# A change to a kernel

A Trainium2 kernel in raw Bass. Each change is traced through the code before it is run; then its result is given, and at the end why.

## The inputs

From the reference program:

~~~python
D_MODEL = 2048
BATCH = 1
SEQ = 256
DEPTH = 2
N_MEM = 256
MEM_HEADS = 4
MEM_HEAD_DIM = 128
MEM_WIDTH = MEM_HEADS * MEM_HEAD_DIM
MIX_WIDTH = D_MODEL
TOKEN_WIDTH = MIX_WIDTH - MEM_WIDTH
POOL_GROUPS = 4
POOL_WINDOWS = (2, 4, 8, 16)
POOL_GROUP_DIM = TOKEN_WIDTH // POOL_GROUPS
MLA_HEADS = 12
QK_NOPE_DIM = 128
QK_ROPE_DIM = 64
V_HEAD_DIM = 128
Q_LORA_RANK = 512
KV_LORA_RANK = 512
ROPE_THETA = 10000.0
Q_BLOCK = 128
MLA_SCALE = (QK_NOPE_DIM + QK_ROPE_DIM) ** -0.5
MLA_IN_WIDTH = Q_LORA_RANK + KV_LORA_RANK + QK_ROPE_DIM + MEM_WIDTH
MLA_OUT_WIDTH = MLA_HEADS * V_HEAD_DIM + MEM_WIDTH
D_FF = 5632
CONV_WIDTH = 3
N_POOL_LAYERS = (DEPTH + 1) // 2
N_MLA_LAYERS = DEPTH // 2
ALPHA = (2 * DEPTH) ** 0.25
BETA = (8 * DEPTH) ** -0.25
LN_EPS = 1e-5
RMS_EPS = 1e-6
kernel_name = "hybrid_pool_mla_memory_encoder"
~~~

The reference program's inputs, by name, type and shape:

~~~text
x: float32 [1, 256, 2048]
mem: float32 [1, 256, 2048]
positions: int32 [1, 256]
pool_w_in: float32 [1, 2048, 2048]
pool_group_w: float32 [1, 4, 384, 384]
pool_scale: float32 [1, 1536]
pool_w_out: float32 [1, 2048, 2048]
mla_w_in: float32 [1, 2048, 1600]
mla_q_norm_g: float32 [1, 512]
mla_kv_norm_g: float32 [1, 512]
mla_w_uq: float32 [1, 512, 2304]
mla_w_uk: float32 [1, 512, 1536]
mla_w_uv: float32 [1, 512, 1536]
mla_w_out: float32 [1, 2048, 2048]
mem_w_kv: float32 [2, 2048, 1024]
ln1_g: float32 [2, 2048]
ln1_b: float32 [2, 2048]
ln2_g: float32 [2, 2048]
ln2_b: float32 [2, 2048]
ffn_w_up: float32 [2, 2048, 11264]
ffn_conv_w: float32 [2, 3, 11264]
ffn_conv_b: float32 [2, 11264]
ffn_w_down: float32 [2, 5632, 2048]
~~~

## The kernel

This version passes the check below. Parts that the changes do not touch are left out, as marked.

~~~python
from contextlib import ExitStack
import concourse.bass as bass
from concourse import mybir
P = 128
F32 = mybir.dt.float32
F32R = mybir.dt.float32r
I32 = mybir.dt.int32
ALU = mybir.AluOpType
ACT = mybir.ActivationFunctionType
AX_X = mybir.AxisListType.X
RING = 4
UNIT = 1024
BANK = 512
HEAD = 128
ROPE = 64
WINDOWS = (2, 4, 8, 16)
PAD = 8
MAGIC = 1.5 * 2.0 ** 23
TWO_PI_PARTS = (6.28125, 1.9350051879882812e-03, 3.0199159819e-07)
class Steps:
    def __init__(self, engine, sem):
        self.engine, self.sem, self.n, self.turn = engine, sem, 0, 0
    def done(self, instruction):
        instruction.then_inc(self.sem, 1)
        self.n += 1
        return self.n
    def wait(self, n=None):
        self.engine.wait_ge(self.sem, (self.n if n is None else n) + self.turn)
    def loop(self, i, per_turn):
        self.first, self.per_turn = self.n, per_turn
        self.turn = i * per_turn
    def end_loop(self, turns):
        assert self.n - self.first == self.per_turn, (self.n - self.first, self.per_turn)
        self.turn = 0
        self.n = self.first + self.per_turn * turns
def encoder_trunk(nc, x, mem, positions, pool_w_in, pool_group_w, pool_scale, pool_w_out, mla_w_in,
                  mla_q_norm_g, mla_kv_norm_g, mla_w_uq, mla_w_uk, mla_w_uv, mla_w_out, mem_w_kv,
                  ln1_g, ln1_b, ln2_g, ln2_b, ffn_w_up, ffn_conv_w, ffn_conv_b, ffn_w_down, inv_freq, out):
    _, S, D = x.shape
    DEPTH = ffn_w_up.shape[0]
    FF = ffn_w_down.shape[1]
    KC = D // P
    FC = FF // P
    TB = S // P
    MEM_HEADS = mem_w_kv.shape[2] // (2 * HEAD)
    MLA_HEADS = mla_w_uk.shape[2] // HEAD
    QL = mla_w_uq.shape[1]
    LC = QL // P
    POOL_CH = D - MEM_HEADS * HEAD
    POOL_CHUNKS = POOL_CH // P
    GC = POOL_CHUNKS // len(WINDOWS)
    ALPHA = (2 * DEPTH) ** 0.25
    MEM_SCALE = HEAD ** -0.5
    MLA_SCALE = (HEAD + ROPE) ** -0.5
    assert (S, D, DEPTH, FC, MEM_HEADS, MLA_HEADS, LC) == (256, 2048, 2, 44, 4, 12, 4)
    UG = KC // 2
    DG = FC // 2
    FG = FC // 4
    U_IN0 = 2 * UG
    U_K = [0, U_IN0 + 4 * UG]
    U_GW = U_K[1] + UG
    U_OUT = [U_GW + 6, 0]
    U_V = [UG, U_OUT[0] + 4 * UG]
    U_UP = [U_V[1] + UG, 0]
    U_DOWN = [U_UP[0] + 2 * FG * UG, 0]
    U_IN1 = U_DOWN[0] + 4 * DG
    U_UQ = U_IN1 + 3 * UG + 2
    U_QR = U_UQ + 6
    U_UK = U_QR + 3
    U_UV = U_UK + 6
    U_OUT[1] = U_UV + 6
    U_UP[1] = U_OUT[1] + 4 * UG
    U_DOWN[1] = U_UP[1] + 2 * FG * UG
    U_END = U_DOWN[1] + 4 * DG
    G_IN0, G_GW, G_OUT0 = 2, 7, 10
    G_K, G_V = [0, 6], [1, G_OUT0 + 4]
# ... lines 77 to 79 left out
    G_UQ = G_IN1 + 4
    G_QR = G_UQ + 3
    G_UK = G_QR + 2
    G_UV = G_UK + 3
    G_OUT1 = G_UV + 3
    G_OUT = [G_OUT0, G_OUT1]
    G_UP = [G_UP0, G_OUT1 + 4]
    G_DOWN = [G_DOWN0, G_OUT1 + 4 + 2 * FG]
    H_K, H_IN0 = [0, 5], 1
    H_GW = H_K[1] + 1
    H_OUT = [H_GW + 3, 0]
    H_UP = [H_OUT[0] + 3, 0]
    H_DOWN = [H_UP[0] + 2 * FG, 0]
    H_IN1 = H_DOWN[0] + 3
    H_UQ = H_IN1 + 4
    H_QR = H_UQ + 3
    H_UK = H_QR + 2
# ... lines 97 to 99 left out
    kv_scratch = nc.dram_tensor("kv_scratch", (P, 8 * S), F32, kind="Internal").ap()
    with ExitStack() as ctx:
        def sb(name, shape, dt=F32):
            return ctx.enter_context(nc.sbuf_tensor(name, shape, dt))
        def sem(name):
            return ctx.enter_context(nc.semaphore(name))
# ... lines 106 to 109 left out
        KB = 1024
# ... lines 111 to 114 left out
        XY = base0
        AR = XY + KC * 2 * S * 4
        TR = AR + FC * 2 * S * 4
        assert nc.sbuf_base == TR + 3088 * 4, (nc.sbuf_base, TR)
        def at(name, shape, offset, dt=F32):
            return nc.alloc_sbuf_tensor_at(name, shape, dt, offset=offset)
# ... lines 121 to 176 left out
        ps = ctx.enter_context(nc.psum_tensor("ps", [P, 8, BANK], F32))
# ... lines 178 to 253 left out
        def bank_set(g):
            return (g % 2) * 4
        def first_cols(g, nb=4):
            return ps[:, bank_set(g):bank_set(g) + nb, 0:S]
        def second_cols(g, nb=4):
            return ps[:, bank_set(g):bank_set(g) + nb, S:2 * S]
        def stat_banks(k):
            b = bank_set(LN_AT[k][4]) + 2
            return b, b + 1
        def head_bank(l, kind, n):
            banks = ((4, 5, 6, 7, 0, 1, 2, 3), (2, 3, 0, 1, 4, 5, 6, 7))[l]
            return banks[{"scores": n % 3, "turned": 3 + n % 3, "out": 6 + n % 2}[kind]]
        def wide(t, n):
            return t.to_broadcast([P, n, S])
        LN_AT = [(0, 0, U_OUT[0], UG, G_OUT[0], H_OUT[0]), (0, 1, U_DOWN[0], DG, G_DOWN[0], H_DOWN[0]),
                 (1, 0, U_OUT[1], UG, G_OUT[1], H_OUT[1]), (1, 1, U_DOWN[1], DG, G_DOWN[1], H_DOWN[1])]
        OUT_TURN = POOL_CHUNKS // 2
        SINGLES = 4
        PIECES = [(c, 1) for c in range(SINGLES)] + [(c, 2) for c in range(SINGLES, KC, 2)]
        NP = len(PIECES)
        EARLY = 2
        U_NEXT = [U_V[1], U_IN1, U_UP[1], U_END]
        def pieces_in(j):
            return sum(c <= 2 * j + 1 for c, _ in PIECES)
        def splits_after(k, p):
            if k == 0:
                return min(U_NEXT[0] + RING + 2 + p, U_UP[0] + RING + 2)
            first_left = RING if p > 1 else RING - 1
            return U_NEXT[k] + max(first_left, min(PIECES[p][0] // 2, RING + 2 if k != 1 else KC))
        HEADS = [[("mem", h) for h in range(MEM_HEADS)],
                 [("mem", h) for h in range(MEM_HEADS)] + [("mla", h) for h in range(MLA_HEADS)]]
        HEAD0 = [0, MEM_HEADS]
        FIRST_STEPS, LAST_STEPS = range(2), [range(2, len(heads) + 3) for heads in HEADS]
        def y_chunk(l, n):
            kind, h = HEADS[l][n]
            return POOL_CHUNKS + h if kind == "mem" else h
        def n_loads(u):
            if U_QR <= u < U_QR + 3:
                return LC
            return 2 if U_GW <= u < U_GW + 6 or U_IN1 + 2 * UG <= u < U_IN1 + 2 * UG + 2 or U_UQ <= u < U_QR else 1
        def landed(u):
            return 16 * sum(n_loads(v) for v in range(u % RING, u + 1, RING))
        @block.sync
        def _(sp):
            def load(u, src, turn=0):
                s = u % RING
                if u >= RING:
                    sp.wait_ge(lo_ready, u - RING + 1 + turn)
                sp.dma_start(raw[:, s, :].rearrange("p (a b) -> p a b", a=2), src).then_inc(raw_landed[s], 16)
            def load_parts(u, parts):
                s = u % RING
                assert len(parts) == n_loads(u)
                sp.wait_ge(lo_ready, u - RING + 1)
                for cols, n, src in parts:
                    if cols is None:
                        dst = raw[:, s, :].rearrange("p (c w) -> p c w", c=8)[:, :, n * ROPE:(n + 1) * ROPE]
                    else:
                        dst = raw[:, s, cols].rearrange("p (a b) -> p a b", a=n)
                    sp.dma_start(dst, src).then_inc(raw_landed[s], 16)
            def rows(w):
                return w.rearrange("(c p) n -> p c n", p=P)
            def load_groups(u0, w, cols, n_units, first=0):
                for g, c in enumerate(cols):
                    for j in range(n_units):
                        r = 2 * ((j + first) % n_units)
                        load(u0 + g * n_units + j, rows(w)[:, r:r + 2, c:c + 512])
            def load_group_loop(u0, w, n_groups, n_units):
                with sp.Fori(0, n_groups // 2) as i:
                    for g in range(2):
                        for j in range(n_units):
                            load(u0 + g * n_units + j,
                                 rows(w)[:, 2 * j:2 * j + 2,
                                         bass.ds(i * 1024 + g * 512, 512)],
                                 i * (2 * n_units))
            for q in range(4):
                sp.dma_start(mem_rows[:, :, q * 512:(q + 1) * 512],
# ... lines 330 to 350 left out
            load_groups(U_IN0, pool_w_in[0], (POOL_CH, 0, 512, 1024), UG)
            load_groups(U_K[1], mem_w_kv[1], (0,), UG)
            for r in range(6):
                blocks = [divmod(2 * r + h, GC) for h in range(2)]
# ... lines 355 to 359 left out
            def load_ffn(l):
                with sp.Fori(0, FG) as i:
                    for h in range(2):
                        for j in range(UG):
                            load(U_UP[l] + h * UG + j,
                                 rows(ffn_w_up[l])[:, 2 * j:2 * j + 2, bass.ds(i * 512 + h * FF, 512)], i * (2 * UG))
                load_group_loop(U_DOWN[l], ffn_w_down[l], 4, DG)
# ... lines 367 to 385 left out
            load_groups(U_UK, mla_w_uk[0], (0, 512, 1024), 2)
            load_groups(U_UV, mla_w_uv[0], (0, 512, 1024), 2)
            load_groups(U_OUT[1], mla_w_out[0], (0, 512, 1024, 1536), UG, OUT_TURN)
            load_ffn(1)
# ... lines 390 to 394 left out
        def walk(eng, split):
            state = [0]
            def to(n):
                n = min(n, U_END)
                while state[0] < n:
                    u = state[0]
                    turns = (n - u) // RING
                    calm = all(landed(v + RING * (turns - 1)) - landed(v) == 16 * (turns - 1) for v in range(u, u + RING)) \
                        if turns > 1 else False
                    if turns > 1 and calm and u >= RING:
                        with eng.Fori(0, turns) as i:
                            for j in range(RING):
                                split(u + j, i * RING, i * 16)
                        state[0] += RING * turns
                    else:
                        split(u, 0, 0)
                        state[0] += 1
            def skip(n):
                state[0] = n
            return to, skip
        @block.scalar
        def _(act):
            step = Steps(act, act_step)
            def split(u, turn, turn16):
                s = u % RING
                act.wait_ge(raw_landed[s], landed(u) + turn16)
                if u >= RING:
                    act.wait_ge(units_done, u - RING + 1 + turn)
                act.activation(w_hi[:, s, :], raw[:, s, :], ACT.Copy).then_inc(hi_ready, 1)
            split_to, skip_to = walk(act, split)
            def half_out(e, g, dst, nb=4):
                split_to(e + RING)
                act.wait_ge(units_done, e)
                act.activation(dst, first_cols(g, nb), ACT.Copy).then_inc(halves, 1)
            for j in range(KC // 2):
                act.wait_ge(mem_turned, j + 1)
                act.activation(mem_hl[:, 2 * j:2 * j + 2, 0:S], ps[:, j, :].rearrange("p (a b) -> p a b", a=2),
                               ACT.Copy).then_inc(mem_hi, 1)
            split_to(RING)
            act.wait_ge(trig, 1)
            act.activation(sin_t[:, 0, :], angle[:], ACT.Sin).then_inc(trig_done, 1)
            act.wait_ge(trig, 2)
            act.activation(cos_t[:, 0, :], turns[:], ACT.Sin).then_inc(trig_done, 1)
            def memory_keys(l):
                half_out(U_K[l] + UG, G_K[l], kv_mem[l][:, 0, :].rearrange("p (a b) -> p a b", a=4))
            memory_keys(0)
            split_to(U_IN0 + RING)
            for j in range(KC // 2):
# ... lines 443 to 445 left out
                act.activation(xy[:, 2 * j:2 * j + 2, 0:S], bank, ACT.Copy).then_inc(x_hi, 1)
            def attention(l, steps):
                heads, h0 = HEADS[l], HEAD0[l]
                n = len(heads)
                for s in steps:
                    if s < n:
                        scale = MEM_SCALE if heads[s][0] == "mem" else MLA_SCALE
                        act.wait_ge(neg_max, h0 + s + 1)
                        if s >= 3:
                            act.wait_ge(probs_turned, h0 + s - 2)
                        for t in range(TB):
                            ins = act.activation(probs[l][s % 3][:, t, :], ps[:, head_bank(l, "scores", s), t * S:(t + 1) * S], ACT.Exp,
                                                 bias=soft[:, 1, 2 * s + t:2 * s + t + 1], scale=scale,
                                                 accum_out=soft[:, 2, 2 * s + t:2 * s + t + 1])
                        ins.then_inc(exps, 1)
                    if 2 <= s < n + 2:
                        h = s - 2
                        act.wait_ge(probs_turned, h0 + h + 1)
                        if h >= 2:
                            act.wait_ge(heads_out, h0 + h - 1)
                        act.activation(probs_t[l][h % 2][:].rearrange("p a b -> p (a b)"),
                                       ps[:, head_bank(l, "turned", h), :], ACT.Copy).then_inc(probs_t_ready, 1)
                    if s >= 3:
                        h = s - 3
                        act.wait_ge(heads_out, h0 + h + 1)
                        act.activation(xy[:, y_chunk(l, h), 0:S], ps[:, head_bank(l, "out", h), 0:S],
                                       ACT.Copy).then_inc(y_hi, 1)
            def layer_norm(k):
                l, which, u0, n_units, g0, _ = LN_AT[k]
                for g in range(3):
                    if g:
                        act.wait_ge(evacuated, g0 + g)
                    if g == 1:
                        split_to(u0 + 2 * n_units + 1)
                        act.wait_ge(stat_done, 3 * k + 1)
                        act.activation(shift[:], ps[:, stat_banks(k)[0], 0:S], ACT.Copy, scale=1.0 / 512) \
                            .then_inc(shift_ready, 1)
                    half_out(u0 + (g + 1) * n_units, g0 + g, first_half[k][:])
                    if g == 1:
                        for gg, dst in ((0, sum_dd[k]), (1, squares[k])):
                            split_to(u0 + 2 * n_units + RING + gg + 1)
                            act.wait_ge(shifted, 4 * k + gg + 1)
                            act.activation(dst[:], res[:, 4 * gg:4 * gg + 4, :], ACT.Square).then_inc(squared, 1)
                    if g == 2:
                        act.wait_ge(sq_used, 2 * k + 1)
                        act.wait_ge(evacuated, g0 + 3)
                        act.activation(squares[k][:], res[:, 8:12, :], ACT.Square).then_inc(squared, 1)
                step.wait()
                step.done(act.activation(sqrt_warm[:], eps[:], ACT.Sqrt))
                split_to(u0 + 4 * n_units + RING - 1)
                act.wait_ge(sq_used, 2 * k + 2)
                for h in range(2):
                    act.wait_ge(shifted, 4 * k + 3 + h)
                    act.activation(squares[k][:, 2 * h:2 * h + 2, :], res[:, 12 + 2 * h:14 + 2 * h, :],
                                   ACT.Square).then_inc(squared, 1)
                if k == 0:
                    split_to(U_NEXT[0] + RING + 1)
                act.wait_ge(var_ready, k + 1)
                act.activation(std[:], var[:], ACT.Sqrt, bias=eps[:, 0:1]).then_inc(std_ready, 1)
                if k == 0:
                    split_to(U_NEXT[0] + RING + 2)
                gain, bias = ln_col[:, 2 * which, l, :], ln_col[:, 2 * which + 1, l, :]
                def add_bias(p):
                    c = PIECES[p][0]
                    if k < 3:
                        act.wait_ge(x_ready, KC // 2 + NP * k + p + 1)
                    act.activation(res[:, c, :], res[:, c, :], ACT.Identity, bias=bias[:, c:c + 1]).then_inc(affine, 1)
                for p, (c0, n) in enumerate(PIECES):
                    if p == SINGLES and k < 3:
                        add_bias(p - 1)
                    act.wait_ge(normed, NP * k + p + 1)
                    if n == 2:
                        for c in range(c0, c0 + n):
                            ins = act.activation(res[:, c, :], res[:, c, :], ACT.Identity, scale=gain[:, c:c + 1],
                                                 bias=bias[:, c:c + 1])
                        ins.then_inc(affine, 1)
                        if k < 3:
                            act.wait_ge(affine, NP * k + p + 1)
                            act.activation(xy[:, c0:c0 + n, 0:S], res[:, c0:c0 + n, :], ACT.Copy).then_inc(x_hi, 1)
                    elif k == 3:
                        add_bias(p)
                    else:
                        act.activation(xy[:, c0, 0:S], res[:, c0, :], ACT.Identity, bias=bias[:, c0:c0 + 1]) \
                            .then_inc(x_hi, 1)
                        if p:
                            add_bias(p - 1)
                    split_to(splits_after(k, p))
            def ffn(l):
                u0 = U_UP[l]
                A = RING + 2
                split_to(u0 + A)
                act.wait_ge(pad_zero, l + 1)
                act.activation(silu_warm[:], eps[:], ACT.Silu)
                with act.Fori(0, FG) as i:
                    def ahead(a, b):
                        for j in range(a, b):
                            split(u0 + j, i * (2 * UG), i * (2 * UG // RING * 16))
                    ahead(A, UG + RING)
                    act.wait_ge(units_done, i * (2 * UG) + (u0 + UG))
                    act.activation(h_pad[:, :, 1:S + 1], first_cols(G_UP[l]), ACT.Copy).then_inc(halves, 1)
                    ahead(UG + RING, UG + A + 4)
                    act.wait_ge(conv_gate, i + (FG * l + 1))
                    act.activation(gate[:], gate[:], ACT.Silu).then_inc(silu_done, 1)
                    ahead(UG + A + 4, 2 * UG + RING)
                    act.wait_ge(units_done, i * (2 * UG) + (u0 + 2 * UG))
                    act.activation(h_pad[:, :, 1:S + 1], first_cols(G_UP[l] + 1), ACT.Copy).then_inc(halves, 1)
                    ahead(2 * UG + RING, 2 * UG + A)
                    act.wait_ge(product, i + (FG * l + 1))
                    act.wait_ge(kv_saved, 16)
                    act.activation(act_hl[:, bass.ds(i * 4, 4), 0:S], val[:], ACT.Copy).then_inc(act_hi, 1)
                skip_to(u0 + A + 2 * FG * UG)
            half_out(U_IN0 + UG, G_IN0, q_mem[0][:])
            act.wait_ge(pads_ready, 1)
            for g in range(3):
                half_out(U_IN0 + (2 + g) * UG, G_IN0 + 1 + g, u_pad[:, 4 * g:4 * g + 4, PAD:PAD + S])
            for k in range(len(WINDOWS)):
                if k == 3:
                    split_to(U_K[1] + 6 + RING)
                    attention(0, FIRST_STEPS)
                    memory_keys(1)
                    attention(0, LAST_STEPS[0])
                split_to(min(U_K[1] + RING + 3 * k, U_GW + RING))
                act.wait_ge(pool_diff, k + 1)
                act.activation(pooled[:, GC * k:GC * k + GC, 0:S], u_pad[:, GC * k:GC * k + GC, PAD:PAD + S],
                               ACT.Copy).then_inc(pool_hi, 1)
            for g in range(3):
                split_to(U_GW + 2 * (g + 1) + RING - 1)
                act.wait_ge(units_done, U_GW + 2 * (g + 1))
                if g == 2:
                    act.wait_ge(pool_y_ready, 1)
                for b in range(4):
                    ins = act.activation(y_pool[g % 2][:, b, :], ps[:, bank_set(G_GW + g) + b, 0:S], ACT.Copy,
                                         scale=misc_col[:, 4 * g + b:4 * g + b + 1])
# ... lines 579 to 603 left out
            def swap_halves(g, src, dst, quarters=range(4)):
                act.wait_ge(evacuated, g + 1)
                for q in quarters:
                    r, w = 32 * (q ^ 1), 32 * q
                    ins = act.activation(dst[w:w + 32, :, :], src[r:r + 32, :, :], ACT.Copy)
                ins.then_inc(swapped, 1)
            e = U_IN1
            latent_norm(0, e + UG, G_IN1, POOL_CHUNKS)
            latent_norm(1, e + 2 * UG, G_IN1 + 1, POOL_CHUNKS + LC)
            half_out(e + 2 * UG + 2, G_IN1 + 2, k_rope[:], 1)
            swap_halves(G_IN1 + 2, k_rope, k_swap)
            half_out(U_UQ, G_IN1 + 3, q_mem[1][:])
            for g in range(3):
                half_out(U_UQ + 2 * (g + 1), G_UQ + g, q_nope[:, 4 * g:4 * g + 4, :])
            half_out(U_QR + 2, G_QR, q_rope[:, 0:4, :])
            half_out(U_QR + 3, G_QR + 1, q_rope[:, 4:6, :], 2)
            for g in range(3):
                half_out(U_UK + 2 * (g + 1), G_UK + g, k_nope[:, 4 * g:4 * g + 4, :])
                if g < 2:
                    swap_halves(G_QR + 1, q_rope, q_swap, (2 * g, 2 * g + 1))
            split_to(U_UV + 4 + RING)
            attention(1, FIRST_STEPS)
            split_to(U_OUT[1] + RING)
            attention(1, LAST_STEPS[1])
            layer_norm(2)
            ffn(1)
            layer_norm(3)
            for j in range(KC // 2):
                act.wait_ge(final_turned, j + 1)
                act.activation(out_rows[:, :, 2 * j * P:(2 * j + 2) * P],
                               ps[:, j, :].rearrange("p (t b) -> p t b", t=2), ACT.Copy).then_inc(out_copied, 1)
        @block.vector
        def _(dve):
            step = Steps(dve, dve_step)
            def split(u, turn, turn16):
                s = u % RING
                dve.wait_ge(hi_ready, u + 1 + turn)
                dve.tensor_tensor(w_lo[:, s, :], raw[:, s, :], w_hi[:, s, :], ALU.subtract).then_inc(lo_ready, 1)
            split_to, skip_to = walk(dve, split)
            def add_half(e, g, h, dst, nb=4):
                split_to(e + RING)
                dve.wait_ge(halves, h + 1)
                dve.tensor_tensor(dst, dst, second_cols(g, nb), ALU.add).then_inc(evacuated, 1)
            def rows_out(e, g, dst):
                split_to(e + RING)
                dve.wait_ge(units_done, e)
                b = bank_set(g)
                dve.tensor_copy(dst, ps[:, b:b + TB, :]).then_inc(evacuated, 1)
            for j in range(KC // 2):
                dve.wait_ge(mem_hi, j + 1)
                dve.tensor_tensor(mem_hl[:, 2 * j:2 * j + 2, S:2 * S], ps[:, j, :].rearrange("p (a b) -> p a b", a=2),
                                  mem_hl[:, 2 * j:2 * j + 2, 0:S], ALU.subtract).then_inc(mem_ready, 1)
            split_to(RING)
            dve.wait_ge(pos_landed, 32)
            for q in range(4):
                step.done(dve.memset(sign[32 * q:32 * q + 32, :], -1.0 if q % 2 == 0 else 1.0))
            step.done(dve.tensor_copy(turns[:], pos_i[:]))
            step.wait()
            step.done(dve.tensor_scalar(angle[:], turns[:], freq[:, 0:1], None, ALU.mult))
# ... lines 663 to 678 left out
            def heads_of(t):
                return t.rearrange("p (a b) -> p a b", a=4)
            def memory_keys(l):
                add_half(U_K[l] + UG, G_K[l], H_K[l], heads_of(kv_mem[l][:, 0, :]))
            def memory_values(l):
                rows_out(U_V[l] + UG, G_V[l], kv_mem[l][:, 1, :].rearrange("p (a b) -> p a b", a=TB))
            memory_keys(0)
            memory_values(0)
            def x_lo(c, n, src):
                dve.tensor_tensor(xy[:, c:c + n, S:2 * S], src, xy[:, c:c + n, 0:S], ALU.subtract).then_inc(x_ready, 1)
# ... lines 689 to 697 left out
            dve.tensor_copy(misc_col[:], ps[:, 2, P:P + POOL_CHUNKS + 2 * LC]).then_inc(params_ready, 1)
            def attention(l, steps):
                heads, h0 = HEADS[l], HEAD0[l]
                n = len(heads)
                for s in steps:
                    if s < n:
                        scale = MEM_SCALE if heads[s][0] == "mem" else MLA_SCALE
                        c = slice(2 * s, 2 * s + TB)
                        dve.wait_ge(scores_ready, h0 + s + 1)
                        scores = ps[:, head_bank(l, "scores", s), :].rearrange("p (a b) -> p a b", a=TB)
                        step.done(dve.tensor_reduce(soft[:, 0, c], scores, AX_X, ALU.max))
                        step.wait()
                        dve.tensor_scalar(soft[:, 1, c], soft[:, 0, c], -scale, None, ALU.mult).then_inc(neg_max, 1)
                    if 1 <= s <= n:
                        c = slice(2 * (s - 1), 2 * (s - 1) + TB)
                        dve.wait_ge(exps, h0 + s)
                        step.done(dve.reciprocal(soft[:, 3, c], soft[:, 2, c]))
                        step.wait()
                        for t in range(TB):
                            i = 2 * (s - 1) + t
                            ins = dve.tensor_scalar(probs[l][(s - 1) % 3][:, t, :], probs[l][(s - 1) % 3][:, t, :],
                                                    soft[:, 3, i:i + 1], None, ALU.mult)
                        ins.then_inc(probs_ready, 1)
                    if s >= 3:
                        h = s - 3
                        dve.wait_ge(y_hi, h0 + h + 1)
                        y = xy[:, y_chunk(l, h), :]
                        dve.tensor_tensor(y[:, S:2 * S], ps[:, head_bank(l, "out", h), 0:S], y[:, 0:S], ALU.subtract) \
                            .then_inc(y_ready, 1)
            def layer_norm(k):
                l, which, u0, n_units, g0, h0 = LN_AT[k]
                def chunks(g):
                    return res[:, 4 * g:4 * g + 4, :]
                alpha = dict(scalar=ALPHA, op0=ALU.mult)
                shift4 = wide(shift[:].unsqueeze(1), 4)
                for g in range(3):
                    split_to(u0 + (g + 1) * n_units + RING)
                    dve.wait_ge(halves, h0 + g + 1)
                    if g < 2:
                        step.done(dve.scalar_tensor_tensor(out=chunks(g), in0=chunks(g), in1=second_cols(g0 + g),
                                                           op1=ALU.add, **alpha))
                    else:
                        step.done(dve.tensor_tensor(chunks(g), chunks(g), second_cols(g0 + g), ALU.add))
                    step.wait()
                    dve.tensor_tensor(chunks(g), chunks(g), first_half[k][:], ALU.add).then_inc(evacuated, 1)
                    dve.wait_ge(evacuated, g0 + g + 1)
                    if g == 0:
                        step.done(dve.tensor_tensor(fold_b[:], res[:, 0:2, :], res[:, 2:4, :], ALU.add))
                        step.wait()
                        dve.tensor_tensor(fold_a[:], fold_b[:, 0, :], fold_b[:, 1, :], ALU.add).then_inc(col_sum, 1)
                    if g == 1:
                        dve.wait_ge(shift_ready, k + 1)
                        for gg in range(2):
                            dve.tensor_tensor(chunks(gg), chunks(gg), shift4, ALU.subtract).then_inc(shifted, 1)
                        split_to(u0 + 2 * n_units + RING + 1)
                        for gg in (2, 3):
                            step.done(dve.scalar_tensor_tensor(out=chunks(gg), in0=chunks(gg), in1=shift4,
                                                               op1=ALU.subtract, **alpha))
                        split_to(u0 + 2 * n_units + RING + 2)
                        dve.wait_ge(shifted, 4 * k + 2)
                        step.done(dve.tensor_tensor(sum_d[k][:], chunks(0), chunks(1), ALU.add))
# ... lines 759 to 768 left out
                dve.tensor_tensor(sum_dd[k][:, 0, :], fold_b[:, 0, :], fold_b[:, 1, :], ALU.add) \
                    .then_inc(sums_ready, 1)
                e = u0 + 4 * n_units
                split_to(e + RING - 1)
                dve.wait_ge(units_done, e)
# ... lines 774 to 806 left out
                def normalise(p):
                    c0, n = PIECES[p]
                    if p >= EARLY:
                        dve.wait_ge(centred, (NP - EARLY) * k + p - EARLY + 1)
                    if n == 1:
                        ins = dve.scalar_tensor_tensor(out=res[:, c0, :], in0=res[:, c0, :],
                                                       scalar=gain[:, c0:c0 + 1], in1=rstd[:],
                                                       op0=ALU.mult, op1=ALU.mult)
                    else:
                        piece = res[:, c0:c0 + n, :]
                        ins = dve.tensor_tensor(piece, piece, wide(rstd[:].unsqueeze(1), n), ALU.mult)
                    ins.then_inc(normed, 1)
                def remainder(p):
                    if k == 3:
                        return
                    c0, n = PIECES[p]
                    dve.wait_ge(x_hi, KC // 2 + NP * k + p + 1)
                    if n == 1:
                        dve.scalar_tensor_tensor(out=xy[:, c0, S:2 * S], in0=res[:, c0, :],
                                                 scalar=bias[:, c0:c0 + 1], in1=xy[:, c0, 0:S],
                                                 op0=ALU.add, op1=ALU.subtract).then_inc(x_ready, 1)
                    else:
                        x_lo(c0, n, res[:, c0:c0 + n, :])
                    split_to(splits_after(k, p))
# ... lines 831 to 841 left out
            def ffn(l):
                u0 = U_UP[l]
                A = RING + 2
                split_to(u0 + A)
                dve.memset(h_pad[:, :, 0:1], 0.0)
                dve.memset(h_pad[:, :, S + 1:S + 2], 0.0).then_inc(pad_zero, 1)
                def convolve(dst, chunk, between=lambda: None):
                    def col(t, b):
                        return conv_col[:, l, t, bass.ds(chunk + b, 1)]
                    done = [step.done(dve.tensor_scalar(dst[:, b, :], h_pad[:, b, 1:S + 1], col(1, b), col(3, b),
                                                        ALU.mult, ALU.add)) for b in range(4)]
                    for t in (0, 2):
                        between()
                        for b in range(4):
                            step.wait(done[b])
                            done[b] = step.done(dve.scalar_tensor_tensor(
                                out=dst[:, b, :], in0=h_pad[:, b, t:t + S], scalar=col(t, b), in1=dst[:, b, :],
                                op0=ALU.mult, op1=ALU.add))
                with dve.Fori(0, FG) as i:
                    step.loop(i, 24)
                    at_ = [A]
                    def ahead(n):
                        for j in range(at_[0], n):
                            split(u0 + j, i * (2 * UG), 0)
                        at_[0] = n
                    def hidden(half):
                        g = G_UP[l] + half
                        dve.wait_ge(halves, i * 2 + (H_UP[l] + half + 1))
                        dve.tensor_tensor(h_pad[:, :, 1:S + 1], h_pad[:, :, 1:S + 1], second_cols(g), ALU.add) \
                            .then_inc(evacuated, 1)
                        dve.wait_ge(evacuated, i * 2 + (g + 1))
# ... lines 873 to 879 left out
                    convolve(val, i * 4 + FC, lambda: ahead(at_[0] + 1))
                    assert at_[0] == 2 * UG + A
                    dve.wait_ge(silu_done, i + (FG * l + 1))
                    step.wait()
                    dve.tensor_tensor(val[:], val[:], gate[:], ALU.mult).then_inc(product, 1)
                    dve.wait_ge(act_hi, i + (FG * l + 1))
                    a = act_hl[:, bass.ds(i * 4, 4), :]
                    dve.tensor_tensor(a[:, :, S:2 * S], val[:], a[:, :, 0:S], ALU.subtract).then_inc(act_ready, 1)
                step.end_loop(FG)
                skip_to(u0 + A + 2 * FG * UG)
            add_half(U_IN0 + UG, G_IN0, H_IN0, q_mem[0][:])
            for g in range(3):
                add_half(U_IN0 + (2 + g) * UG, G_IN0 + 1 + g, H_IN0 + 1 + g, u_pad[:, 4 * g:4 * g + 4, PAD:PAD + S])
            for k in range(len(WINDOWS)):
                if k == 3:
                    split_to(U_K[1] + 6 + RING)
                    attention(0, FIRST_STEPS)
                    memory_keys(1)
                    attention(0, LAST_STEPS[0])
                split_to(min(U_K[1] + RING + 3 * k, U_GW + RING))
                u = u_pad[:, GC * k:GC * k + GC, PAD:PAD + S]
                dve.wait_ge(windowed, k + 1)
                dve.tensor_tensor(u, win[(k + 1) % 2][:, :, PAD:PAD + S], u, ALU.subtract).then_inc(pool_diff, 1)
                dve.wait_ge(pool_hi, k + 1)
                p = pooled[:, GC * k:GC * k + GC, :]
                dve.tensor_tensor(p[:, :, S:2 * S], u, p[:, :, 0:S], ALU.subtract).then_inc(pooled_ready, 1)
            for g in range(3):
                split_to(U_GW + 2 * (g + 1) + RING - 1)
                dve.wait_ge(halves, H_GW + g + 1)
                yp = y_pool[g % 2]
                for b in range(4):
# ... lines 911 to 942 left out
            def rotate(n, t, swap, width):
                dve.wait_ge(swapped, (1, 3)[n - 1])
                step.done(dve.tensor_tensor(t[:], t[:], cos_t[:].to_broadcast([P, width, S]), ALU.mult))
                step.done(dve.tensor_tensor(swap[:], swap[:], sin_t[:].to_broadcast([P, width, S]), ALU.mult))
                step.wait()
                dve.tensor_tensor(t[:], t[:], swap[:], ALU.add).then_inc(rope_ready, 1)
            latent_norm(0, U_IN1 + UG, G_IN1, H_IN1)
            latent_norm(1, U_IN1 + 2 * UG, G_IN1 + 1, H_IN1 + 1)
            add_half(U_IN1 + 2 * UG + 2, G_IN1 + 2, H_IN1 + 2, k_rope[:], 1)
            dve.wait_ge(trig_done, 2)
            rotate(1, k_rope, k_swap, 1)
            add_half(U_UQ, G_IN1 + 3, H_IN1 + 3, q_mem[1][:])
            for g in range(3):
                add_half(U_UQ + 2 * (g + 1), G_UQ + g, H_UQ + g, q_nope[:, 4 * g:4 * g + 4, :])
            add_half(U_QR + 2, G_QR, H_QR, q_rope[:, 0:4, :])
            add_half(U_QR + 3, G_QR + 1, H_QR + 1, q_rope[:, 4:6, :], 2)
            for g in range(3):
                add_half(U_UK + 2 * (g + 1), G_UK + g, H_UK + g, k_nope[:, 4 * g:4 * g + 4, :])
            for g in range(3):
                rows_out(U_UV + 2 * (g + 1), G_UV + g, v_mla[:, :, 512 * g:512 * g + 512])
                if g == 0:
                    rotate(2, q_rope, q_swap, MLA_HEADS // 2)
                if g == 1:
                    attention(1, FIRST_STEPS)
            split_to(U_OUT[1] + RING)
            attention(1, LAST_STEPS[1])
            layer_norm(2)
            ffn(1)
            layer_norm(3)
        @block.gpsimd
        def _(pool):
            step = Steps(pool, pool_step)
            step.done(pool.memset(ident[:], 0.0))
            step.wait()
            step.done(pool.affine_select(out=ident[:], in_=ident[:], compare_op=ALU.not_equal, fill=1.0, base=0,
                                         pattern=[[-1, P]], channel_multiplier=1))
            step.wait()
            pool.memset(ones[:], 1.0).then_inc(consts_ready, 1)
# ... lines 981 to 1021 left out
        def _(pe):
            def multiply(u, g, rhs, chunks, nb=4, width=512, first=False, last=False, turn=0, narrow=False):
                s, b0 = u % RING, bank_set(g)
                pe.wait_ge(lo_ready, u + 1 + turn)
                for c in range(chunks):
                    x_hl = rhs(c)
                    end = last and c == chunks - 1
                    for b in range(nb):
                        at_ = c * width + b * P
                        hi, lo = w_hi[:, s, at_:at_ + P], w_lo[:, s, at_:at_ + P]
                        bank = ps[:, b0 + b, :]
                        if narrow:
                            pe.matmul(bank[:, 0:S], hi, x_hl[:, 0:S], start=first and c == 0, stop=False)
                            pe.matmul(bank[:, 0:S], hi, x_hl[:, S:2 * S], start=False, stop=False)
                            ins = pe.matmul(bank[:, 0:S], lo, x_hl[:, 0:S], start=False, stop=end)
                        elif end:
                            pe.matmul(bank[:, S:2 * S], lo, x_hl[:, 0:S], start=False, stop=False)
                            ins = pe.matmul(bank, hi, x_hl, start=False, stop=True)
                        else:
                            pe.matmul(bank, hi, x_hl, start=first and c == 0, stop=False)
                            ins = pe.matmul(bank[:, S:2 * S], lo, x_hl[:, 0:S], start=False, stop=False)
                ins.then_inc(units_done, 1)
# ... lines 1044 to 1056 left out
            def banks_free(g, turn=0):
                pe.wait_ge(evacuated, g - 1 + turn)
            def xy_chunk(j):
                return lambda c: xy[:, 2 * j + c, :]
            def column_sums(bank, src):
                return pe.matmul(ps[:, bank, 0:S], ones[:], src, start=True, stop=True)
            pe.wait_ge(consts_ready, 1)
            for j in range(KC // 2):
# ... lines 1065 to 1069 left out
                ins.then_inc(mem_turned, 1)
            def memory_group(u, g, kind, units=range(UG)):
                for j in units:
                    pe.wait_ge(mem_ready, j + 1)
                    (multiply, multiply_rows)[kind](u + j, g, lambda c: mem_hl[:, 2 * j + c, :], 2,
                                                    first=j == 0, last=j == UG - 1)
            for kind in range(2):
                pe.wait_ge(mem_ready, 4 * (kind + 1))
                memory_group((U_K, U_V)[kind][0], kind, kind)
            pe.wait_ge(evacuated, 1)
            pe.wait_ge(x_landed, 16)
# ... lines 1081 to 1099 left out
            def attention(l, steps):
                heads, h0 = HEADS[l], HEAD0[l]
                n = len(heads)
                kv = (kv_mem[0], kv_back)[l]
                for s in steps:
                    if s < n:
                        kind, h = heads[s]
                        if kind == "mla" and h == 0:
                            pe.wait_ge(rope_ready, 2)
                        if s >= 3:
                            pe.wait_ge(exps, h0 + s - 2)
                        q = q_mem[l][:, h, :] if kind == "mem" else q_nope[:, h, :]
                        k = kv[:, 0, h * S:(h + 1) * S] if kind == "mem" else k_nope[:, h, :]
                        for t in range(TB):
                            bank = ps[:, head_bank(l, "scores", s), t * S:(t + 1) * S]
                            rot = kind == "mla"
                            ins = pe.matmul(bank, q[:, t * P:(t + 1) * P], k, start=True, stop=not rot)
                            if rot:
                                r = ROPE * (h % 2)
                                ins = pe.matmul(bank, q_rope[r:r + ROPE, h // 2, t * P:(t + 1) * P],
                                                k_rope[r:r + ROPE, 0, :], start=False, stop=True)
                        ins.then_inc(scores_ready, 1)
                    if s == 2:
                        pe.wait_ge(evacuated, (G_GW, G_OUT[1])[l])
                    if 2 <= s < n + 2:
                        h = s - 2
                        pe.wait_ge(probs_ready, h0 + h + 1)
                        if h >= 3:
                            pe.wait_ge(probs_t_ready, h0 + h - 2)
                        for m in range(TB):
                            for t in range(TB):
                                ins = pe.transpose(ps[:, head_bank(l, "turned", h), m * S + t * P:m * S + (t + 1) * P],
                                                   probs[l][h % 3][:, t, m * P:(m + 1) * P], ident[:])
                        ins.then_inc(probs_turned, 1)
                    if s >= 3:
                        n_, (kind, h) = s - 3, heads[s - 3]
                        pe.wait_ge(probs_t_ready, h0 + n_ + 1)
                        if n_ >= 2:
                            pe.wait_ge(y_ready, h0 + n_ - 1)
                        for m in range(TB):
                            v = kv[:, 1, m * 512 + h * HEAD:m * 512 + (h + 1) * HEAD] if kind == "mem" \
                                else v_mla[:, m, h * HEAD:(h + 1) * HEAD]
                            ins = pe.matmul(ps[:, head_bank(l, "out", n_), 0:S], v, probs_t[l][n_ % 2][:, m, :],
                                            start=m == 0, stop=m == TB - 1)
                        ins.then_inc(heads_out, 1)
            def early_sums(k):
                b_d, b_dd = stat_banks(k)
                pe.wait_ge(sums_ready, 2 * k + 2)
                pe.matmul(ps[:, b_d, 0:S], ones[:], fold_a[:], start=True, stop=False)
                pe.matmul(ps[:, b_dd, 0:S], ones[:], sum_dd[k][:, 0, :], start=True, stop=False)
            def last_sums(k):
                for i, (bank, rows_) in enumerate(zip(stat_banks(k), ((sum_d[k], (0, 1)), (squares[k], (0, 2))))):
                    for h in range(2):
                        pe.wait_ge(tail_sum, 4 * k + 2 * i + h + 1)
                        ins = pe.matmul(ps[:, bank, 0:S], ones[:], rows_[0][:, rows_[1][h], :], start=False, stop=h == 1)
                    ins.then_inc(stat_done, 1)
# ... lines 1156 to 1228 left out
                    for j in range(DG - RING, DG):
                        multiply(u + j, gg, lambda c: act_hl[:, 2 * j + c, :], 2, last=j == DG - 1,
                                 narrow=g == 3)
                last_sums(k)
            pe.wait_ge(params_ready, 4)
            for g in range(4):
                banks_free(G_IN0 + g)
                for j in range(UG):
                    if g == 0:
                        pe.wait_ge(x_ready, j + 1)
                        if j == 0:
                            pe.wait_ge(x_ready, 8)
                    multiply(U_IN0 + g * UG + j, G_IN0 + g, xy_chunk(j), 2, first=j == 0, last=j == UG - 1)
            banks_free(G_K[1])
            memory_group(U_K[1], G_K[1], 0, range(6))
            pe.wait_ge(evacuated, G_K[1])
            attention(0, FIRST_STEPS)
            memory_group(U_K[1], G_K[1], 0, range(6, UG))
            attention(0, LAST_STEPS[0])
            pe.wait_ge(probs_t_ready, HEAD0[1])
            for r in range(6):
                u, g = U_GW + r, G_GW + r // 2
                s = u % RING
                if r == 2:
                    pe.wait_ge(y_ready, HEAD0[1])
                if r % 2 == 0:
                    banks_free(g)
                pe.wait_ge(lo_ready, u + 1)
                for h in range(2):
                    w, b = divmod(2 * r + h, GC)
                    pe.wait_ge(pooled_ready, w + 1)
                    bank = ps[:, bank_set(g) + 2 * (r % 2) + h, :]
# ... lines 1261 to 1309 left out
                        bank, xc = ps[:, b0 + b, :], qn_hl[:, c, :]
                        if c == LC - 1:
                            pe.matmul(bank[:, S:2 * S], lo, xc[:, 0:S], start=False, stop=False)
                            ins = pe.matmul(bank, hi, xc, start=False, stop=True)
                        else:
                            pe.matmul(bank, hi, xc, start=c == 0, stop=False)
                            pe.matmul(bank[:, S:2 * S], lo, xc[:, 0:S], start=False, stop=False)
                ins.then_inc(units_done, 1)
            pe.wait_ge(latent_ready, 2)
            for n in range(3):
                banks_free(G_UK + n)
                for j in range(2):
                    multiply(U_UK + 2 * n + j, G_UK + n, lambda c: kvn_hl[:, 2 * j + c, :], 2, first=j == 0, last=j == 1)
            for n in range(3):
                if n == 2:
                    pe.wait_ge(evacuated, G_UV)
                    pe.wait_ge(kv_loaded, 16)
                    attention(1, FIRST_STEPS)
                banks_free(G_UV + n)
                for j in range(2):
                    multiply_rows(U_UV + 2 * n + j, G_UV + n, lambda c: kvn_hl[:, 2 * j + c, :], 2,
                                  first=j == 0, last=j == 1)
            pe.wait_ge(evacuated, G_UV + 2)
            attention(1, LAST_STEPS[1])
            mix_out(1)
            ffn(1)
            pe.wait_ge(var_ready, 4)
            pe.wait_ge(evacuated, G_DOWN[1] + 4)
            for j in range(KC // 2):
# ... lines 1339 to 1344 left out
LN_EPS = 1e-5
RMS_EPS = 1e-6
_INS = ["x", "mem", "positions", "pool_w_in", "pool_group_w", "pool_scale", "pool_w_out", "mla_w_in", "mla_q_norm_g",
        "mla_kv_norm_g", "mla_w_uq", "mla_w_uk", "mla_w_uv", "mla_w_out", "mem_w_kv", "ln1_g", "ln1_b", "ln2_g",
        "ln2_b", "ffn_w_up", "ffn_conv_w", "ffn_conv_b", "ffn_w_down"]
def kernel(**inputs):
# ... lines 1351 to 1356 left out
    for name in _INS:
        a = _np.ascontiguousarray(inputs[name])
        arrays[f"in_{name}_dram"] = a
        args.append(nc.dram_tensor(f"in_{name}_dram", a.shape, _mybir.dt.from_np(a.dtype), kind="ExternalInput").ap())
    half = ROPE // 2
    freqs = _np.float32(10000.0) ** (-_np.arange(0, ROPE, 2, dtype=_np.float32) / _np.float32(ROPE))
    arrays["rotary_freq"] = _np.ascontiguousarray(_np.tile(freqs, P // half).reshape(P, 1).astype(_np.float32))
    args.append(nc.dram_tensor("rotary_freq", (P, 1), _mybir.dt.float32, kind="ExternalInput").ap())
    shape = inputs["x"].shape
    args.append(nc.dram_tensor("out_0_dram", shape, _mybir.dt.float32, kind="ExternalOutput").ap())
# ... lines 1367 to 1370 left out
~~~

## The check

Each version is built for the chip and then run in the instruction-level simulator with its race detector on. The run must end, and the outputs must be finite and agree with the reference within bounds. A version can fail by a data race, a semaphore race, a deadlock, NaN or inf, wrong values, a read of memory that it has not written, or a refusal by the build. The simulator fills memory that was never written with NaN and refuses most reads of bytes that still belong to an earlier tile.

## Change 1, to the kernel above

~~~diff
--- before.py
+++ after.py
@@ -423,7 +423,7 @@
                 act.activation(w_hi[:, s, :], raw[:, s, :], ACT.Copy).then_inc(hi_ready, 1)
             split_to, skip_to = walk(act, split)
             def half_out(e, g, dst, nb=4):
-                split_to(e + RING)
+                split_to(e + RING - 1)
                 act.wait_ge(units_done, e)
                 act.activation(dst, first_cols(g, nb), ACT.Copy).then_inc(halves, 1)
             for j in range(KC // 2):
@@ -559,9 +559,9 @@
             for g in range(3):
                 half_out(U_IN0 + (2 + g) * UG, G_IN0 + 1 + g, u_pad[:, 4 * g:4 * g + 4, PAD:PAD + S])
             for k in range(len(WINDOWS)):
+                if k == 2:
+                    attention(0, FIRST_STEPS)
                 if k == 3:
-                    split_to(U_K[1] + 6 + RING)
-                    attention(0, FIRST_STEPS)
                     memory_keys(1)
                     attention(0, LAST_STEPS[0])
                 split_to(min(U_K[1] + RING + 3 * k, U_GW + RING))
@@ -621,7 +621,7 @@
                 half_out(U_UK + 2 * (g + 1), G_UK + g, k_nope[:, 4 * g:4 * g + 4, :])
                 if g < 2:
                     swap_halves(G_QR + 1, q_rope, q_swap, (2 * g, 2 * g + 1))
-            split_to(U_UV + 4 + RING)
+            split_to(U_UV + 2 + RING)
             attention(1, FIRST_STEPS)
             split_to(U_OUT[1] + RING)
             attention(1, LAST_STEPS[1])
@@ -641,11 +641,11 @@
                 dve.tensor_tensor(w_lo[:, s, :], raw[:, s, :], w_hi[:, s, :], ALU.subtract).then_inc(lo_ready, 1)
             split_to, skip_to = walk(dve, split)
             def add_half(e, g, h, dst, nb=4):
-                split_to(e + RING)
+                split_to(e + RING - 1)
                 dve.wait_ge(halves, h + 1)
                 dve.tensor_tensor(dst, dst, second_cols(g, nb), ALU.add).then_inc(evacuated, 1)
             def rows_out(e, g, dst):
-                split_to(e + RING)
+                split_to(e + RING - 1)
                 dve.wait_ge(units_done, e)
                 b = bank_set(g)
                 dve.tensor_copy(dst, ps[:, b:b + TB, :]).then_inc(evacuated, 1)
@@ -731,7 +731,7 @@
                 alpha = dict(scalar=ALPHA, op0=ALU.mult)
                 shift4 = wide(shift[:].unsqueeze(1), 4)
                 for g in range(3):
-                    split_to(u0 + (g + 1) * n_units + RING)
+                    split_to(u0 + (g + 1) * n_units + RING - 1)
                     dve.wait_ge(halves, h0 + g + 1)
                     if g < 2:
                         step.done(dve.scalar_tensor_tensor(out=chunks(g), in0=chunks(g), in1=second_cols(g0 + g),
@@ -891,9 +891,9 @@
             for g in range(3):
                 add_half(U_IN0 + (2 + g) * UG, G_IN0 + 1 + g, H_IN0 + 1 + g, u_pad[:, 4 * g:4 * g + 4, PAD:PAD + S])
             for k in range(len(WINDOWS)):
+                if k == 2:
+                    attention(0, FIRST_STEPS)
                 if k == 3:
-                    split_to(U_K[1] + 6 + RING)
-                    attention(0, FIRST_STEPS)
                     memory_keys(1)
                     attention(0, LAST_STEPS[0])
                 split_to(min(U_K[1] + RING + 3 * k, U_GW + RING))
@@ -961,9 +961,9 @@
             for g in range(3):
                 rows_out(U_UV + 2 * (g + 1), G_UV + g, v_mla[:, :, 512 * g:512 * g + 512])
                 if g == 0:
+                    attention(1, FIRST_STEPS)
+                if g == 1:
                     rotate(2, q_rope, q_swap, MLA_HEADS // 2)
-                if g == 1:
-                    attention(1, FIRST_STEPS)
             split_to(U_OUT[1] + RING)
             attention(1, LAST_STEPS[1])
             layer_norm(2)
@@ -1119,7 +1119,7 @@
                                 ins = pe.matmul(bank, q_rope[r:r + ROPE, h // 2, t * P:(t + 1) * P],
                                                 k_rope[r:r + ROPE, 0, :], start=False, stop=True)
                         ins.then_inc(scores_ready, 1)
-                    if s == 2:
+                    if s == 3:
                         pe.wait_ge(evacuated, (G_GW, G_OUT[1])[l])
                     if 2 <= s < n + 2:
                         h = s - 2
@@ -1240,10 +1240,10 @@
                             pe.wait_ge(x_ready, 8)
                     multiply(U_IN0 + g * UG + j, G_IN0 + g, xy_chunk(j), 2, first=j == 0, last=j == UG - 1)
             banks_free(G_K[1])
-            memory_group(U_K[1], G_K[1], 0, range(6))
+            memory_group(U_K[1], G_K[1], 0, range(4))
             pe.wait_ge(evacuated, G_K[1])
             attention(0, FIRST_STEPS)
-            memory_group(U_K[1], G_K[1], 0, range(6, UG))
+            memory_group(U_K[1], G_K[1], 0, range(4, UG))
             attention(0, LAST_STEPS[0])
             pe.wait_ge(probs_t_ready, HEAD0[1])
             for r in range(6):
@@ -1321,7 +1321,7 @@
                 for j in range(2):
                     multiply(U_UK + 2 * n + j, G_UK + n, lambda c: kvn_hl[:, 2 * j + c, :], 2, first=j == 0, last=j == 1)
             for n in range(3):
-                if n == 2:
+                if n == 1:
                     pe.wait_ge(evacuated, G_UV)
                     pe.wait_ge(kv_loaded, 16)
                     attention(1, FIRST_STEPS)
~~~

### Trace

Step 1. Hunks in order.
- ACT `half_out`, DVE `add_half`, `rows_out` and the DVE `layer_norm` loop: `split_to` stops one unit earlier (`w_hi`, `w_lo`; `hi_ready`, `lo_ready`).
- ACT and DVE pooling loop: `attention(0, FIRST_STEPS)` moves from k=3 to k=2 and `split_to(U_K[1] + 6 + RING)` goes (`soft`, `probs[0]`, banks 4 and 5).
- ACT before `attention(1, FIRST_STEPS)`: split bound `U_UV + 4 + RING` becomes `U_UV + 2 + RING`.
- DVE UV loop: attention at g=0, `rotate(2, ...)` at g=1 (`q_rope`, `q_swap`, `rope_ready`).
- PE attention: the `evacuated` wait moves from s=2 to s=3.
- PE: `memory_group` ranges 6/2 become 4/4; `attention(1, FIRST_STEPS)` moves to n=1.

Step 2. Constants. UG=8, so U_IN0=16, U_K[1]=48, U_GW=56, U_OUT[0]=62, U_V[1]=94, U_UP[0]=102, U_DOWN[0]=278, U_IN1=366, U_UQ=392, U_QR=398, U_UK=401, U_UV=407, U_OUT[1]=413. G_K[1]=6 and G_GW=7. The lines giving G_IN1 are left out. The printed sequence suggests G_UV=53 and G_OUT[1]=56. Bank parity below rests on that.

Step 3. `half_out` with e. The old last split unit was e+3, which waits `units_done` e. The new last is e+2, which waits e-1. Is the wait for the group lost? `act.wait_ge(units_done, e)` follows directly, so the PSUM read is still ordered. Unit e-1 on PE needs `lo_ready` e, and DVE has split through e+2 by its own bound. No cycle appears.

Step 4. `add_half` reads `second_cols(g)`. Did the dropped split carry the PE ordering? `dve.wait_ge(halves, h + 1)` does, because ACT increments `halves` only after `units_done` e. `rows_out` has its own `units_done` wait. Both are closed by those lines.

Step 5. `layer_norm`, g=0: DVE splits to u0+n+3, evacuates and emits `col_sum` with no further need of PE. For g=1, ACT splits to u0+2n+1 before `stat_done`; DVE now wants `hi_ready` u0+2n+3 instead of u0+2n+4, which is a weaker demand. ACT reaches that in `half_out`, before DVE needs `halves`. DVE then continues to `split_to(u0 + 2 * n_units + RING + 1)` as before. For g=2, the bound u0+3n+3 matches ACT's. `mix_out` and part of `layer_norm` are left out; on the printed lines, demands on ACT only fall. The units then missing from `lo_ready` are supplied by the next split, and `evacuated` no longer waits for them.

Step 6. First part of memory keys, layer 0. After the IN0 groups, the last e is 48 and the state is 51. k=0 splits to 52, k=1 to 55. Unit 54 on ACT waits `units_done` 51, which PE reaches in units 48 to 50. PE `range(4)` runs units 48..51 and needs `lo_ready` 52, and 55 is supplied. Then `pe.wait_ge(evacuated, G_K[1])` asks 6, meaning group 5 is evacuated; DVE did that before the pooling loop. Scores go to banks 4 and 5, while open group 6 sits in banks 0 to 3. The bank-wide clear of the written bits described on the Trainium skill's PSUM page therefore cannot touch it.

Step 7. Can ACT and DVE meet at k=2? DVE has finished k=0,1 with `pool_hi` 2, and ACT has finished `pool_diff` 2. Then `scores_ready` 1, `neg_max` 1, `exps` 1, and the same for step 1. After it both split to 58: ACT unit 57 waits `units_done` 54. PE units 52 and 53 need `lo_ready` 54, already present. Units 54 and 55 need 55 and 56, where unit 55 on ACT waits only 52. At k=3, `memory_keys(1)` splits to 59; unit 58 waits 55, then `units_done` 56 arrives. No cycle closes.

Step 8. Moved `evacuated` wait, l=0. At s=2, scores use bank 6 and h=0 is turned into bank 7. Neither belongs to group 6 (banks 0 to 3). At s=3, scores use bank 4 after `exps` 1; the wait for 7 then precedes the turn into bank 0 and the output into bank 2. The first touch of banks 0 to 3 is behind the wait.

Step 9. Same wait, l=1. Banks: scores 2,3,0; turned 1,4,5; out 6,7. Group 53 reads out of 4,5, group 54 out of 0,1 (`ps[:, b:b + TB, :]`), group 55 out of 4,5. The FIRST scores at n=1 write banks 2 and 3, last held by group 52, and `pe.wait_ge(evacuated, G_UV)` asks 53. Group 54 stays in banks 0 and 1 if `multiply_rows`, left out, matches the read. LAST s=2 writes banks 0 and 1, closed by `pe.wait_ge(evacuated, G_UV + 2)`. s=3 turns into bank 4, behind the wait for 56. V reads of `v_mla` begin later still.

Step 10. UV phase liveness. ACT after UK has split to 410, then to 413: unit 412 waits `units_done` 409. PE has run units 407 and 408, so exactly 409 is available before its attention. Those units need `lo_ready` 409; DVE has 410. DVE `rows_out` g=0 splits to 412 with `hi_ready` 412, which ACT meets, then enters attention alongside PE and ACT.

Step 11. After it, DVE g=1 splits to 414. ACT unit 413 waits `units_done` 410, and PE unit 409 needs `lo_ready` 410 and `evacuated` 53. It runs. PE unit 410 gives 411, so DVE evacuates group 54. For units 411 and 412 PE needs `lo_ready` 413, covered by 414, and group 53 evacuated. DVE g=2 splits to 416; ACT unit 415 waits 412, reached after unit 411. ACT unit 416 waits 413, the end of UV. The chain runs through.

Step 12. `rotate(2, ...)` at g=1 waits `swapped` 3, which ACT signalled before its attention. PE reads the rotated rows first at s=4, behind `pe.wait_ge(rope_ready, 2)`. Memory heads 0 and 1 use only `q_mem[1]` and `kv_back`, so early scores do not need rotation. `kv_loaded` is still waited for; its issuing line is left out.

Step 13. Does the later rotation collide with a buffer sharing bytes with `q_swap`? Exp on `probs[1]` at steps 0 and 1 and the g=1 write of `v_mla` used to follow rotation and are no longer held by it. The address table is left out, so an overlay cannot be shown or excluded. The `probs[0]` writes, now before the k=2 pooling, carry the same unseen question.

Step 14. DVE read-after-write inside attention still has `step.wait()` between maximum, scale and reciprocal. The Trainium skill's VectorE page calls for a semaphore there, and those lines are unchanged.

Step 15. Forecast: no printed line gives a cycle, a bank conflict or a lost order. The riskiest new access is scoring into banks 2 and 3 at n=1, closed by `pe.wait_ge(evacuated, G_UV)`. The s=3 move is closed by the disjoint banks at s=2. The remaining doubt is an unseen overlay with `q_swap`, which would show as a race. A pass is expected.

Verdict before the run: it passes the check (chance of passing: 77 in 100).

### Result

The version passed the check.

## Why change 1 passed

A near version deadlocked:

~~~text
DeadlockException: Deadlock detected!
simulate(): machine quiescent with 42 timeline(s) still parked — deadlock:
  core 0 I-1922: parked on SemWait { wait: SyncWait { sync_type: semaphore, id: 108, ant_name: Some("evacuated"), wait_mode: sem_ge_imm, wait_value: Some(11), wait_reg: None }, receive_overhead_ns: 4 }
  core 0 I-303: parked on SemWait { wait: SyncWait { sync_type: semaphore, id: 105, ant_name: Some("lo_ready"), wait_mode: sem_ge_imm, wait_value: Some(74), wait_reg: None }, receive_overhead_ns: 0 }
[cut]
~~~

From that version to this one:

~~~diff
--- before.py
+++ after.py
@@ -732,5 +732,5 @@
                 shift4 = wide(shift[:].unsqueeze(1), 4)
                 for g in range(3):
-                    split_to(u0 + (g + 1) * n_units + RING)
+                    split_to(u0 + (g + 1) * n_units + RING - 1)
                     dve.wait_ge(halves, h0 + g + 1)
                     if g < 2:
~~~

The place most easily broken is the first group of `layer_norm(0)`: U_OUT[0]=62, eight units per group, G_OUT[0]=10. ACT's `half_out` with e=70 now splits only to `split_to(e + RING - 1)`=73, so `hi_ready` is 73. After its wait for `units_done` 70 and its copy, ACT comes to `act.wait_ge(evacuated, g0 + g)`, value 11, with no further split.

In the near version DVE still had `split_to(u0 + (g + 1) * n_units + RING)`=74. Unit 73 there waits for `hi_ready` 74 before DVE adds the group and raises `evacuated` to 11. ACT splits unit 73 only after that, so each waits for the other.

The message fits. `evacuated` 11 at I-1922 is likely the ACT wait. `lo_ready` 74 at I-303 is either PE's `multiply` of unit 73 or SP's load of unit 77; the message names no engine, and DVE's park is not in the part printed.

Here `split_to(u0 + (g + 1) * n_units + RING - 1)` stops DVE at 73, level with ACT. DVE evacuates, ACT goes on to unit 73, and PE follows. The deciding rule comes from the code: before an evacuation that ACT awaits, DVE may not demand a unit that ACT splits only after that wait.

On a chip. No chip run of this version is shown, and a pass in the simulator leaves that open.

The trace in hindsight. The forecast was right. Step 5 decided it, with correct bounds, but for g=0 it never set DVE's 73 beside ACT's 73 and the following wait for `evacuated` 11, the pair the near version breaks. Step 14's "between maximum, scale and reciprocal" is false: `step.wait()` follows the maximum and follows the reciprocal; before the reciprocal stands `dve.wait_ge(exps, h0 + s)`. The other counts hold on recount. Step 2 inferred the G_IN1 chain, Step 5 left `mix_out` open, Step 9 leaned on the unprinted `multiply_rows`, Step 12 on the `kv_loaded` issuer, and Step 13 on the address table. The pass shows no race reported from the Step 13 overlay in the simulator; it does not show the layout.

To carry over. When the split-ahead bound of one engine is lowered, compare it with the other engine's bound at each matching group, and check that no unit demanded before `evacuated` is incremented is produced only after the producer's wait on `evacuated`.
